# A change to a kernel

A Trainium2 kernel in Tile. Each change is traced through the code before it is run; then its result is given, and at the end why.

## The inputs

From the reference program:

~~~python
D_MODEL = 1024
BATCH = 1
SEQ = 1024
DEPTH = 2
CTX_LEN = 256
GRID_W = 64
CHUNK = 64
EPS = 1e-6
MLSTM_HEAD_DIM = 128
MLSTM_WIDTH = D_MODEL // 2
MLSTM_HEADS = MLSTM_WIDTH // MLSTM_HEAD_DIM
S5_WIDTH = D_MODEL - MLSTM_WIDTH
S5_GROUP = 16
S5_GROUPS = S5_WIDTH // S5_GROUP
S5_STATE = 64
GDN_HEAD_DIM = 128
GDN_WIDTH = D_MODEL
GDN_HEADS = GDN_WIDTH // GDN_HEAD_DIM
FFN_HIDDEN = ((8 * D_MODEL + 3 * 256 - 1) // (3 * 256)) * 256
EVEN_IN = 4 * MLSTM_WIDTH + 4 * MLSTM_HEADS + S5_WIDTH
ODD_IN = 4 * GDN_WIDTH + 4 * GDN_HEADS
kernel_name = "hybrid_mlstm_s5_gdn_prefix_dit"
~~~

The reference program's inputs, by name, type and shape:

~~~text
x: float32 [1, 1024, 1024]
c: float32 [1, 1024]
ctx: float32 [1, 256, 1024]
c_ctx: float32 [1024]
ada_w: float32 [2, 1024, 6144]
ada_b: float32 [2, 6144]
norm1_w: float32 [2, 1024]
norm2_w: float32 [2, 1024]
ffn_w1: float32 [2, 1024, 2816]
ffn_w3: float32 [2, 1024, 2816]
ffn_w2: float32 [2, 2816, 1024]
final_norm_w: float32 [1024]
ev_w_in: float32 [1, 1024, 2576]
ev_i_bias: float32 [1, 2, 4]
ev_f_bias: float32 [1, 2, 4]
ev_head_norm_w: float32 [1, 512]
ev_lam_re: float32 [1, 2, 32, 64]
ev_lam_im: float32 [1, 2, 32, 64]
ev_log_dt: float32 [1, 2, 32]
ev_b_re: float32 [1, 2, 32, 64, 16]
ev_b_im: float32 [1, 2, 32, 64, 16]
ev_c_re: float32 [1, 2, 32, 16, 64]
ev_c_im: float32 [1, 2, 32, 16, 64]
ev_d: float32 [1, 512]
ev_w_glu: float32 [1, 512, 1024]
ev_w_out: float32 [1, 1024, 1024]
od_w_in: float32 [1, 1024, 4128]
od_conv_w: float32 [1, 3, 3, 1, 3072]
od_a_log: float32 [1, 2, 8]
od_dt_bias: float32 [1, 2, 8]
od_head_norm_w: float32 [1, 1024]
od_w_out: float32 [1, 1024, 1024]
~~~

## The kernel

This version passes the check below. Parts that the changes do not touch are left out, as marked.

~~~python
from contextlib import ExitStack
import concourse.bass as bass
import concourse.tile as tile
from concourse import mybir
F32 = mybir.dt.float32
F32R = mybir.dt.float32r
BF16 = mybir.dt.bfloat16
I32 = mybir.dt.int32
AF = mybir.ActivationFunctionType
ALU = mybir.AluOpType
AX = mybir.AxisListType
PSUM = bass.MemoryType.PSUM
DRAM = bass.MemoryType.DRAM
P = 128
D = 1024
KB = D // P
NCTX = 256
NLAT = 1024
T = NCTX + NLAT
NCH = T // P
CHUNKS = [(0, 256), (256, 512), (768, 512)]
EPS = 1e-6
BIG = -1.0e30
# ... lines 24 to 30 stand in the diff
    def __init__(self, tc, ins, out, dumps=None, stop=None):
        self.tc = tc
        self.nc = tc.nc
        self.ins = ins
        self.out = out
        self.dumps = dumps or {}
        self.stop = stop
    def dump(self, name, ap):
        if name in self.dumps:
            self.nc.sync.dma_start(out=self.dumps[name], in_=ap)
    def pool(self, name, bufs=1, space=None, st=None, other=False):
        if other:
            self.tc.swap_default_side()
            try:
                return self.pool(name, bufs, space, st)
            finally:
                self.tc.swap_default_side()
        kw = {} if space is None else {"space": space}
        if space is not DRAM:
            kw["reuse_waits"] = "tile"
        return (st or self.ctx).enter_context(self.tc.tile_pool(name=name, bufs=bufs, **kw))
# ... lines 52 to 60 left out
        self.ones = c.tile([P, P], F32, name="ones")
        nc.vector.memset(self.ones, 1.0)
    def rsqrt(self, out, v, pool, shape, iters=3):
        nc = self.nc
        t = pool.tile(shape, I32, name="rs_i")
        nc.vector.tensor_scalar(out=t, in0=v.bitcast(I32), scalar1=1, scalar2=None,
                                op0=ALU.logical_shift_right)
        nc.vector.tensor_scalar(out=out.bitcast(I32), in0=t, scalar1=-1.0, scalar2=float(0x5F3759DF),
                                op0=ALU.mult, op1=ALU.add)
        a = pool.tile(shape, F32, name="rs_a")
        for _ in range(iters):
# ... lines 72 to 90 stand in the diff
        mm = self.nc.tensor.matmul
        mm(ps, lh, rh, start=first, stop=False)
        mm(ps, lh, rl, start=False, stop=False)
        mm(ps, ll, rh, start=False, stop=last)
    def dense(self, w, rhs, kb, n, c0=0, order=None, mid=0):
        ps = self.psd.tile([P, 512], F32, name="pd")
        for j, k in enumerate(order or range(kb)):
            if mid and j == kb // 2:
                self.pull(mid)
            self.mm3(ps[:, :n], (w[0][:, k, c0:c0 + P], w[1][:, k, c0:c0 + P]), rhs(k), j == 0, j == kb - 1)
        return ps[:, :n]
    def cond_prepare(self):
        nc, ins = self.nc, self.ins
        with self.tc.tile_pool(name="cp", bufs=1) as cp:
# ... lines 105 to 108 left out
            nc.scalar.activation(out=th, in_=rows, func=AF.Tanh, scale=0.5)
            nc.vector.scalar_tensor_tensor(out=th, in0=th, scalar=1.0, in1=rows, op0=ALU.add, op1=ALU.mult)
            ps = self.psm.tile([P, 512], F32, name="c_ps", tag="pm")
# ... lines 112 to 117 left out
            for i in range(2):
                br = cp.tile([48, P], F32, name=f"b_rows{i}")
                nc.sync.dma_start(out=br, in_=ins["ada_b"][i].rearrange("(k p) -> k p", p=P))
                pb = self.psm.tile([P, 512], F32, name="b_ps", tag="pm")
# ... lines 122 to 129 left out
            pn = self.psm.tile([P, 512], F32, name="n_ps", tag="pm")
# ... lines 131 to 133 left out
            self.hnw = self.const.tile([P, 4], F32, name="hnw")
            nc.vector.tensor_scalar(out=self.hnw, in0=self.ncols[:, 32:36], scalar1=0.5, scalar2=None, op0=ALU.mult)
# ... lines 136 to 140 left out
    def cond_steps(self, i, m):
        nc = self.nc
        w = self.ins["ada_w"][i]
        ps = self.psm.tile([P, 512], F32, name="a_ps", tag="pm")
        for k in range(KB):
            raw = self.araw.tile([P, D], F32, name="a_raw")
            nc.sync.dma_start(out=raw, in_=w[k * P:(k + 1) * P, m * D:(m + 1) * D])
            for j in range(4):
                nc.tensor.matmul(ps[32 * j:32 * j + 32, :256], self.svec[:, k], raw[:, j * 256:(j + 1) * 256],
# ... lines 150 to 154 left out
        pt = self.psm.tile([P, 512], F32, name="a_pt", tag="pm")
# ... lines 156 to 170 left out
    def norm_rstd(self, ssum_cols, n, scale=1.0 / D):
        nc = self.nc
        v = self.small.tile([P, 16], F32, name="nv")
        nc.vector.tensor_scalar(out=v[:, :n], in0=ssum_cols, scalar1=scale, scalar2=EPS, op0=ALU.mult, op1=ALU.add)
# ... lines 175 to 182 left out
    def norm_feed(self, key, b, x, first=0, last=KB - 1):
        nc = self.nc
        n = x.shape[-1]
        if b == first:
# ... lines 187 to 197 left out
    def norm_sums(self, key, n):
        ps = self.psm.tile([P, 512], F32, name="ns_ps", tag="pm")
        for j in range(n // P):
            for k, t in enumerate(self.sums[key]):
                self.nc.tensor.matmul(ps[:, j:j + 1], t[:, j * P:(j + 1) * P], self.ones[:, 0:1], start=(k == 0), stop=(k == 1))
        return ps[:, :n // P]
    def acts(self, ci):
        n = CHUNKS[ci][1]
        return tuple(self.hy.tile([P, KB, n], F32R, name=f"h{p}{ci}") for p in "hl")
    def norm_part(self, i, s, ci, o, n, hs, rstd=None):
        nc = self.nc
        if rstd is None:
# ... lines 210 to 212 left out
        rb = self.psm.tile([P, 512], F32, name="nb_ps", tag="pm")[:, :n]
# ... lines 214 to 217 left out
        def low(b, tmp):
            nc.vector.scalar_tensor_tensor(out=hl[:, b], in0=tmp, scalar=self.mod[:, i, 24 * s + b, v:v + 1],
                                           in1=hh[:, b].bitcast(F32), op0=ALU.add, op1=ALU.subtract)
        last = None
        for b in range(KB):
# ... lines 223 to 226 left out
            if last is not None:
# ... lines 228 to 232 left out
    def pull(self, n=1):
        for _ in range(n):
            if next(self.side, self_end) is self_end:
# ... lines 236 to 240 left out
    def in_order(self):
        e = mybir.EngineType
        return self.tc.manual_schedule(engines={e.PE, e.Activation, e.DVE, e.Pool})
    def run(self):
        with ExitStack() as ctx:
# ... lines 246 to 248 left out
            self.psd = self.pool("psd", 4, PSUM)
            self.psm = self.pool("psm", 4, PSUM)
            self.wraw = self.pool("wraw", 2)
            self.wsp = self.pool("wsp", 2)
            self.w_lo_engine = self.nc.gpsimd
# ... lines 254 to 256 left out
    def load_x(self):
# ... lines 258 to 260 left out
        for ci, (t0, n) in enumerate(CHUNKS):
            xt = self.xp.tile([P, KB, n], F32, name=f"x{ci}")
            self.x.append(xt)
            src = self.ins["ctx"][0] if ci == 0 else self.ins["x"][0]
            r0 = 0 if ci == 0 else t0 - NCTX
            for j in range(n // P):
                raw = self.araw.tile([P, D], F32, name="a_raw")
                nc.sync.dma_start(out=raw, in_=src[r0 + j * P:r0 + (j + 1) * P, :])
                sq = self.araw.tile([P, D], BF16, name="xsq", bufs=1)
                ti = t0 // P + j
                nc.scalar.activation(out=sq, in_=raw, func=AF.Square, accum_out=self.ssq[:, ti:ti + 1])
# ... lines 272 to 326 left out
    def mlstm_gate_rows(self, hs, gp):
        nc, ins = self.nc, self.ins
        w_in = ins["ev_w_in"][0]
        raw = gp.tile([P, KB, 16], F32, name="wg_raw")
        nc.sync.dma_start(out=raw, in_=w_in[:, 2048:2064].rearrange("(k p) n -> p k n", p=P))
        hi, lo = (self.wsp.tile([P, KB * P], F32R, name=f"w_{x}").rearrange("p (k n) -> p k n", n=P) for x in ("hi", "lo"))
# ... lines 333 to 345 left out
        for ci, (t0, n) in enumerate(CHUNKS):
# ... lines 347 to 349 left out
    def mlstm_gates(self, gk):
# ... lines 351 to 353 left out
        gp = self.pool("mgt", 1, st=tmp)
        gt = gp.tile([P, NCH, 4, 4], F32, name="gtok")
        for c0 in range(0, NCH, 4):
# ... lines 357 to 397 left out
        for c0 in range(0, NCH, 4):
# ... lines 399 to 430 left out
        for c0 in range(0, NCH, 8):
# ... lines 432 to 438 left out
        psm = self.psm.tile([P, 512], F32, name="g_psm", tag="pm")
# ... lines 440 to 477 left out
        for c0, k in ((0, 4), (6, 4), (4, 2)):
# ... lines 479 to 504 left out
        h, c0, k = g
# ... lines 506 to 510 left out
        nc.scalar.copy(out=sst[:, :k * P], in_=pst[:, :k * P])
# ... lines 512 to 529 left out
        h, c0, k = g
# ... lines 531 to 567 left out
        h, c0, k = g
# ... lines 569 to 603 left out
    def take(gen, n):
        for _ in range(n):
            if next(gen, self_end) is self_end:
                return
            yield
    def run_pieces(self, *streams):
        with self.tc.manual_schedule(engines={mybir.EngineType.PE}):
            for _ in self.merge(streams):
                pass
# ... lines 613 to 622 left out
    def s5_poles(self, keep):
        nc, ins = self.nc, self.ins
# ... lines 625 to 630 left out
        with ExitStack() as s1:
# ... lines 632 to 651 left out
            kf, rr, po = new("kf"), new("rr"), new("po")
# ... lines 653 to 760 left out
        self.s5 = (pr, pi, npi, bb, ct)
    def s5_in_matrices(self, st):
# ... lines 763 to 765 left out
        for r in range(2):
            for a0 in range(0, 16, 4):
# ... lines 768 to 780 left out
                for a in range(0, 4, 2):
                    wt = p.tile([P, 2, 2, P], F32, name="s5_wt", bufs=2)
                    pb = self.psm.tile([P, 512], F32, name="s5_pb", tag="pm")
                    for i in range(4):
                        nc.tensor.transpose(pb[:, i * P:(i + 1) * P], w[i % 2][:, a + i // 2].rearrange("p q s -> p (q s)"), self.ident)
                    nc.scalar.copy(out=wt.rearrange("p a i n -> p (a i n)"), in_=pb)
                    nc.sync.dma_start(out=self.wb_dr[a0 + a:a0 + a + 2, :, r].rearrange("a p i n -> p a i n"), in_=wt)
                    yield
    def s5_out_matrices(self):
        nc = self.nc
        V = nc.vector
        pr, pi, npi, bb, ct = self.s5
        with ExitStack() as s1:
# ... lines 794 to 802 left out
            for q in range(4):
                kt = p.tile([P, 240], F32, name="s5_kt", bufs=2)
                for r in range(2):
# ... lines 806 to 813 left out
                    for ri, (b0, b1) in enumerate(((pr, npi), (npi, pr))):
# ... lines 815 to 817 left out
                        ett(o, x1, o, ALU.add if ri == 0 else ALU.subtract)
# ... lines 819 to 822 left out
                    pk = self.psm.tile([P, 512], F32, name="s5_pk", tag="pm")
# ... lines 824 to 830 left out
                    else:
                        V.tensor_copy(kt[:, 0:112], pk[:, 0:112])
                        mid = kt[:, 112:128]
                        V.tensor_tensor(out=mid, in0=mid, in1=pk[:, 112:128], op=ALU.add)
                        V.scalar_tensor_tensor(out=mid, in0=eye, scalar=self.ncols[:, 36 + q:37 + q], in1=mid, op0=ALU.mult, op1=ALU.add)
                        nc.sync.dma_start(out=tv[:, q], in_=bass.AP(kt.tensor, kt.offset, [kt.ap[0], [16, 8], [1, P]]))
                    yield
    def s5_inputs(self, hs, mp):
# ... lines 839 to 841 left out
        for ub in range(4):
            w = self.load_w(w_in, 0, KB, 2064 + ub * P)
            for ci, (t0, n) in enumerate(CHUNKS):
                ps = self.dense(w, lambda k: (hs[ci][0][:, k], hs[ci][1][:, k]), KB, n)
                ut = mp.tile([P, 512], F32, name="mp_t")[:, :n].rearrange("p (s c) -> p s c", s=8)
                nc.scalar.copy(out=ut[:, ::-1], in_=ps.rearrange("p (c s) -> p s c", s=8))
                nc.sync.dma_start(out=self.u_dr[ub * P:(ub + 1) * P, :, t0 // 8:(t0 + n) // 8], in_=ut)
# ... lines 849 to 853 left out
    def s5_states(self, sp, tp):
        nc, C = self.nc, self.C5
# ... lines 856 to 858 left out
        s5l = ExitStack()
        ld = self.pool("s5l", 2, st=s5l)
        for a in range(16):
# ... lines 862 to 864 left out
            wb = ld.tile([P, 2, 2, P], F32, name="s5_wb")
            nc.sync.dma_start(out=wb, in_=self.wb_dr[a])
            for r in range(2):
                ps = self.psm.tile([P, 512], F32, name="s5_ps", tag="pm")
                for ri in range(2):
                    for j in range(2):
                        nc.tensor.matmul(ps[64 * j:64 * j + 64, ri * C:(ri + 1) * C], wb[:, r, ri, 64 * j:64 * j + 64], u[:, j],
                                         start=True, stop=True)
                src = ps[:, :2 * C].rearrange("p (i c) -> p i c", i=2)
                if r == 0:
                    nc.scalar.copy(out=bst[:, :, a, 0, 1:1 + C], in_=src)
                else:
                    nc.scalar.copy(out=bst[:, :, a, 1, 0:32], in_=src[:, :, 0:32])
                    nc.scalar.copy(out=bst[:, :, a, 1, 33:33 + C - 32], in_=src[:, :, 32:C])
                yield
        s5l.close()
# ... lines 881 to 884 left out
        for i in range(1, C):
# ... lines 886 to 898 left out
    def s5_outputs(self, st):
        nc, C, bst = self.nc, self.C5, self.bst
        self.y_dr = self.dr.tile([8, 32, 16, C], F32, name="y5_dr")
        zl = self.pool("s5y", 2, st=st, other=True)
        for a in range(16):
# ... lines 904 to 911 left out
            ps = self.psd.tile([P, 512], F32, name="s5_py", tag="pd")
            for j in range(2):
                o = ps[:, j * C:(j + 1) * C]
# ... lines 915 to 917 left out
                mm(o, w[:, 0], bst[:, j, a, 0, 0:C], start=False, stop=False)
                mm(o[:, 0:32], w[:, 1], bst[:, j, a, 1, 1:33], start=False, stop=False)
                mm(o[:, 32:C], w[:, 1], bst[:, j, a, 1, 34:162], start=False, stop=True)
            n = 2 * C
            y = ps[:, :n]
            g1 = zl.tile([P, 2 * C], F32, name="s5_g1")
# ... lines 924 to 926 left out
            nc.scalar.activation(out=g1, in_=g1, func=AF.Tanh, scale=0.7978845608028654)
            nc.vector.scalar_tensor_tensor(out=g1, in0=g1, scalar=1.0, in1=y, op0=ALU.add, op1=ALU.mult)
            for j in range(2):
                nc.sync.dma_start(out=self.y_dr[:, 2 * a + j], in_=g1[:, j * C:(j + 1) * C])
            yield
    def entry(self):
# ... lines 933 to 935 left out
        hs = []
        nc = self.nc
        for ci, (t0, n) in enumerate(CHUNKS):
            rstd = self.norm_rstd(self.ssq[:, t0 // P:(t0 + n) // P], n // P)
            hs.append(self.acts(ci))
            for _ in self.norm_part(0, 0, ci, 0, n, hs[ci], rstd):
                pass
            nc.sync.dma_start(out=self.x_dr[:, :, t0:t0 + n].rearrange("k p t -> p k t"), in_=self.x[ci])
        return hs
    def mlstm_project(self, hs, mp):
        nc = self.nc
        w_in = self.ins["ev_w_in"][0]
        self.p_dr = self.dr.tile([16, P, T], F32, name="p_dr")
        for h in range(4):
            for i, (f, sc) in ((1, (AF.Copy, 128.0 ** -0.5)), (2, (AF.Copy, 1.0)), (0, (AF.Copy, 1.0)), (3, (AF.Tanh, 0.5))):
                w = self.load_w(w_in, 0, KB, i * 512 + h * P)
                for ci, (t0, n) in enumerate(CHUNKS):
                    ps = self.dense(w, lambda k: (hs[ci][0][:, k], hs[ci][1][:, k]), KB, n)
                    t = mp.tile([P, 512], F32, name="mp_t")[:, :n]
                    nc.scalar.activation(out=t, in_=ps, func=f, scale=sc)
                    nc.sync.dma_start(out=self.p_dr[4 * h + i, :, t0:t0 + n], in_=t)
                    yield
# ... lines 958 to 965 stand in the diff
            raw = gq.tile([P, 4, C], F32, name="glu_raw")
            nc.sync.dma_start(out=raw, in_=self.y_dr[t].rearrange("(k g) q c -> (g q) k c", k=4))
            o = slice(t * C, (t + 1) * C)
            nc.scalar.activation(out=yh[:, :, o], in_=raw, func=AF.Copy, scale=0.5)
# ... lines 970 to 1023 stand in the diff
        for ci in chunks:
            for d in range(half, KB):
                block(d, ws[d - half], ci, 1 if d == half else 2)
                self.pull(1 if d == half else 2)
            self.set_side(after(ci))
    def ffn_load(self, i, m):
        return [self.load_w(self.ins[w][i], 0, KB, m * P) for w in ("ffn_w1", "ffn_w3")]
    def ffn(self, i, chunks, hs, w0, st, cond, unit, after):
        nc, ins = self.nc, self.ins
        w2 = ins["ffn_w2"][i]
        G = 2 if i == 0 else 3
        nt = sum(CHUNKS[ci][1] for ci in chunks)
        gp = self.pool("fg", G + 1, st=st)
# ... lines 1037 to 1040 left out
        def up(m, w, mid=0):
            gh = gp.tile([P, nt], F32R, name="g_hi")
            gl = gp.tile([P, nt], F32R, name="g_lo")
            for ci in chunks:
                t0, n = CHUNKS[ci][0] - T + nt, CHUNKS[ci][1]
                rhs = lambda k: (hs[ci][0][:, k], hs[ci][1][:, k])
                p1 = self.dense(w[0], rhs, KB, n, mid=mid)
                self.pull(mid)
                p3 = self.dense(w[1], rhs, KB, n, mid=4 * mid)
                self.pull(5 * mid)
                th = self.ntmp.tile([P, 512], F32, name="ntmp")
                nc.scalar.activation(out=th[:, :n], in_=p1, func=AF.Tanh, scale=0.5)
                nc.vector.scalar_tensor_tensor(out=th[:, :n], in0=th[:, :n], scalar=1.0, in1=p1, op0=ALU.add, op1=ALU.mult)
                nc.vector.tensor_tensor(out=th[:, :n], in0=th[:, :n], in1=p3, op=ALU.mult)
                nc.scalar.activation(out=gh[:, t0:t0 + n], in_=th[:, :n], func=AF.Copy, scale=0.5)
                nc.vector.scalar_tensor_tensor(out=gl[:, t0:t0 + n], in0=th[:, :n], scalar=0.5, in1=gh[:, t0:t0 + n].bitcast(F32),
                                               op0=ALU.mult, op1=ALU.subtract)
            gates[m] = (gh, gl)
        def down_block(ms, w, d, c0, ci, o, n):
            t0 = CHUNKS[ci][0] - T + nt + o
            rhs = lambda k: (gates[ms[k]][0][:, t0:t0 + n], gates[ms[k]][1][:, t0:t0 + n])
            ps = self.dense(w, rhs, len(ms), n, c0)
# ... lines 1063 to 1065 left out
        def down(ms, last):
            load = lambda d0: self.load_w(w2, ms[0] * P, len(ms), d0 * P, n=nw * P, pool=wp if last and d0 >= 2 * nw else None)
            if not last:
                for d0 in range(0, KB, nw):
                    w = load(d0)
                    for d in range(nw):
                        for ci in chunks:
                            down_block(ms, w, d0 + d, d * P, ci, 0, CHUNKS[ci][1])
                return
            ws = [load(d0) for d0 in range(0, KB, nw)]
            self.order.enter_context(self.in_order())
            for ci in chunks:
                n = min(unit, CHUNKS[ci][1])
                for o in range(0, CHUNKS[ci][1], n):
                    for d in range(KB):
                        down_block(ms, ws[d // nw], d, d % nw * P, ci, o, n)
                        self.norm_feed((ci, o), d, self.x[ci][:, d, o:o + n])
                        self.pull((0, 1, 0, 1, 2, 2, 2, 2)[d])
                    self.set_side(after(ci, o, n))
        groups = [list(range(max(m, 0), m + G)) for m in range(nb % G - G if nb % G else 0, nb, G)]
        up(0, w0, 1)
        self.set_side(iter(()))
        self.order.close()
        def more(m):
            up(m, self.ffn_load(i, m))
            for _ in range(4):
                next(cond, None)
        for gi, ms in enumerate(groups):
            for m in ms[1:]:
                more(m)
            if gi + 1 < len(groups):
                more(groups[gi + 1][0])
            down(ms, gi + 1 == len(groups))
    def layer0(self):
        self.x_dr = self.dr.tile([KB, P, T], F32, name="x_dr")
        self.ydr = self.dr.tile([KB, P, T], F32, name="ydr")
# ... lines 1102 to 1108 stand in the diff
            self.s5k = self.pool("s5q", 1, st=sk)
            with ExitStack() as s1:
                self.xp = self.pool("xp", 1, st=s1)
                self.araw = self.pool("araw", 3, st=s1)
                self.ntmp = self.pool("ntmp", 2, st=s1)
                self.cond_prepare()
                self.s5_poles(mg)
                hs = self.entry()
            s5p = self.pool("s5s", 1, st=s5, other=True), self.pool("s5t", 2, st=s5, other=True)
            mp = self.pool("mp", 2, st=s0, other=True)
            gr = self.pool("mgr", 1, st=s0, other=True)
# ... lines 1120 to 1122 left out
            with ExitStack() as s1:
                self.run_pieces((self.s5_inputs(hs, mp), 12), (self.s5_in_matrices(s1), 16))
            self.run_pieces((rows, 3))
            self.run_pieces((self.take(proj, NP), NP), (self.s5_states(*s5p), 16))
            self.run_pieces((self.take(proj, 3), 3))
            self.run_pieces((self.take(proj, NQ), NQ), (self.s5_out_matrices(), 8))
            sk.close()
            self.run_pieces((self.take(proj, NR), NR), (self.mlstm_gates(mg), 9))
            self.araw = self.pool("araw", 4, st=s0)
            self.run_pieces((proj, 45 - NP - NQ - NR), (self.cond_many([(0, m) for m in range(2, 5)]), 24))
        with ExitStack() as s0:
            wp = self.pool("mh", 1, st=s0)
            dp = self.pool("mh2", 2, st=s0)
            sp = self.pool("mhs", 2, st=s0)
            heads = self.mlstm_outputs(dp, wp, sp)
            s5out = self.s5_outputs(s5)
# ... lines 1139 to 1157 stand in the diff
            return self.norm_part(i, 1, ci, 0, CHUNKS[ci][1], hs[ci])
# ... lines 1159 to 1165 stand in the diff
            self.ffn(i, chunks, hs, w0, s0, self.cond_many(cond), 512 if i == 0 else 256, lambda ci, o, n: after(ci, o, n, hn))
        return hn
    def layer1_norm(self, ci, o, n, hs):
        if o == 0:
            hs[ci] = self.acts(ci)
        yield from self.norm_part(1, 0, ci, o, n, hs[ci])
        if ci > 0:
            t0 = CHUNKS[ci][0] + o
            self.nc.sync.dma_start(out=self.x_dr[:, :, t0:t0 + n].rearrange("k p t -> p k t"), in_=self.x[ci][:, :, o:o + n])
    LCH = 8
    def odd_consts(self, c):
# ... lines 1177 to 1180 left out
        with ExitStack() as s1:
            t = self.pool("oct", 1, st=s1, other=True)
# ... lines 1183 to 1229 left out
    def gdn_gates(self, hs, gk):
        nc, ins = self.nc, self.ins
        tmp = ExitStack()
        gp = self.pool("dgt", 1, st=tmp, other=True)
        w_in = ins["od_w_in"][0]
        raw = gp.tile([P, KB, 32], F32, name="dg_raw")
        nc.sync.dma_start(out=raw, in_=w_in[:, 4096:4128].rearrange("(k p) n -> p k n", p=P))
        hi = gp.tile([P, KB, P], F32R, name="dg_hi")
        lo = gp.tile([P, KB, P], F32R, name="dg_lo")
        for w in (hi, lo):
            nc.vector.memset(w.bitcast(F32), 0.0)
        raw4 = raw.rearrange("p k (g h) -> p k g h", h=8)
        hi4 = hi.rearrange("p k (g x) -> p k g x", x=32)[:, :, :, 0:8]
        lo4 = lo.rearrange("p k (g x) -> p k g x", x=32)[:, :, :, 0:8]
        nc.vector.tensor_copy(hi4, raw4)
        nc.vector.tensor_tensor(out=lo4, in0=raw4, in1=hi4.bitcast(F32), op=ALU.subtract)
        bias = gp.tile([P, 1], F32, name="dg_bias")
# ... lines 1247 to 1249 left out
        grow = gp.tile([P, T], F32, name="dg_row")
        for ci, (t0, n) in enumerate(CHUNKS):
            ps = self.dense((hi, lo), lambda k: (hs[ci][0][:, k], hs[ci][1][:, k]), KB, n)
            nc.scalar.activation(out=grow[:, t0:t0 + n], in_=ps, func=AF.Identity, bias=bias)
        S = [P, 2, NCH, 8]
        gt = gp.tile([P, 4, NCH, 8], F32, name="dg_t")
        for c0 in range(0, NCH, 4):
            k = min(4, NCH - c0)
            pt = self.psm.tile([P, 512], F32, name="dg_pt", tag="pm")
# ... lines 1259 to 1262 left out
        ab = gp.tile([P, 4, NCH, 8], F32, name="dg_ab")
        nc.scalar.activation(out=ab, in_=gt, func=AF.Abs)
        nc.scalar.activation(out=ab, in_=ab, func=AF.Exp, scale=-1.0)
        nc.scalar.activation(out=ab, in_=ab, func=AF.Ln, bias=1.0)
        al = gp.tile([P, 2, 8], F32, name="dg_al")
# ... lines 1268 to 1270 left out
        g = gp.tile(S, F32, name="dg_g")
# ... lines 1272 to 1274 left out
        nc.vector.scalar_tensor_tensor(out=self.lnb.rearrange("p r c h -> p (r c h)"), in0=gt[:, 2:4].rearrange("p r c h -> p (r c h)"), scalar=0.0,
                                       in1=ab[:, 2:4].rearrange("p r c h -> p (r c h)"), op0=ALU.min, op1=ALU.subtract)
# ... lines 1277 to 1279 left out
        ps = self.psm.tile([P, 512], F32, name="dg_ps", tag="pm")
# ... lines 1281 to 1291 left out
        tmp.close()
    def conv_prepare(self, st):
# ... lines 1294 to 1296 left out
        with ExitStack() as s1:
# ... lines 1298 to 1300 left out
            pt = self.psm.tile([P, 512], F32, name="cv_pt", tag="pm")
# ... lines 1302 to 1312 left out
    def conv_input(self, hs, w, img, chunks, mid=0):
        nc = self.nc
        g, l = img
        for ci in chunks:
            t0, n = CHUNKS[ci]
            ps = self.dense(w, lambda k: (hs[ci][0][:, k], hs[ci][1][:, k]), KB, n, mid=mid)
            if ci == 0:
                nc.scalar.copy(out=l[:, 1:1 + NCTX], in_=ps)
            else:
                r0 = 1 + (t0 - NCTX) // 64
                nc.scalar.copy(out=g[:, r0:r0 + n // 64, 1:65], in_=ps.rearrange("p (r c) -> p r c", c=64))
            self.pull(mid)
    def conv_block(self, hs, w0, blk, out, with_ctx, pool):
# ... lines 1326 to 1328 left out
        if blk not in self.early:
            w = self.load_w(self.ins["od_w_in"][0], 0, KB, w0)
            self.conv_input(hs, w, img, (0, 1, 2) if with_ctx else (1, 2), mid=1)
# ... lines 1332 to 1335 left out
        nc.scalar.activation(out=al, in_=g[:, 1:17, 1:65], func=AF.Copy, scale=wc(4))
# ... lines 1337 to 1340 left out
        if with_ctx:
            ac = acc[:, 0:NCTX]
            nc.scalar.activation(out=ac, in_=l[:, 1:1 + NCTX], func=AF.Copy, scale=wc(4))
            for i in (3, 5):
                nc.vector.scalar_tensor_tensor(out=ac, in0=l[:, i - 3:i - 3 + NCTX], scalar=wc(i), in1=ac, op0=ALU.mult, op1=ALU.add)
        for t0 in range(0, off + NLAT, 512):
            n = min(512, off + NLAT - t0)
# ... lines 1348 to 1353 left out
        for c0 in range(0, nch, 4):
# ... lines 1355 to 1366 left out
    def gdn_gate(self, hs, h, qp):
        nc = self.nc
        w = self.load_w(self.ins["od_w_in"][0], 0, KB, 3 * D + h * P)
        for ci in (1, 2):
            t0, n = CHUNKS[ci]
# ... lines 1372 to 1433 left out
        for c0 in (2, 6):
# ... lines 1435 to 1445 left out
        for c0, k in ((0, 2), (2, 4), (6, 4)):
# ... lines 1447 to 1536 left out
    def gdn_inverse(self, h, t, dp, sp):
# ... lines 1538 to 1541 left out
        for c0, k in ((0, 2), (6, 4), (2, 4)):
# ... lines 1543 to 1545 left out
            for lv in range(2):
                if lv == 1:
# ... lines 1548 to 1555 left out
                    nc.scalar.copy(out=flat(r1), in_=pt[:, :k * P])
                    yield
                pw = self.psd.tile([P, 512], F32, name="e_pw", tag="pd")
# ... lines 1559 to 1561 left out
                nc.scalar.copy(out=flat(w1), in_=pw[:, :k * P])
                pp = self.psd.tile([P, 512], F32, name="e_pp", tag="pd")
# ... lines 1564 to 1571 left out
    def gdn_recur(self, h, t, pool, dp, sp):
# ... lines 1573 to 1578 left out
        acc = [self.psd.tile([P, 512], F32, name="e_acc", tag="pd") for _ in range(2)]
# ... lines 1580 to 1583 left out
        banks = lambda nm: [self.psm.tile([P, 512], F32, name=nm, tag="pm")[:, :P] for r in range(2)]
        for i in range(NCH):
# ... lines 1586 to 1589 left out
            else:
                pk, rr = banks("e_pk"), tiles("e_rr")
                for r, c in enumerate(cc):
                    nc.tensor.matmul(pk[r], kT[:, sl[r]], S[r], start=True, stop=True)
                for r, c in enumerate(cc):
                    nc.vector.scalar_tensor_tensor(out=rr[r], in0=pk[r], scalar=nE[:, r, c:c + 1], in1=vt[:, c], op0=ALU.mult, op1=ALU.add)
            pu, u, ud = banks("e_pu"), tiles("e_u"), tiles("e_ud")
            for r, c in enumerate(cc):
                nc.tensor.matmul(pu[r], Y[r][:, c], rr[r], start=True, stop=True)
            for r, c in enumerate(cc):
                if i < NCH - 1:
                    nc.scalar.activation(out=ud[r], in_=pu[r], func=AF.Copy, scale=self.gD[:, h, r, c:c + 1])
            for r, c in enumerate(cc):
                if c >= 2:
                    nc.scalar.copy(out=u[r], in_=pu[r])
            Sn = [None, None]
            if i < NCH - 1:
                ps, Sn = banks("e_ps"), tiles("e_S")
                for r, c in enumerate(cc):
                    nc.tensor.matmul(ps[r], kt[:, c], ud[r], start=True, stop=True)
                for r, c in enumerate(cc):
# ... lines 1611 to 1614 left out
            for r, c in enumerate(cc):
# ... lines 1616 to 1623 left out
        for a in (1, 0):
            nc.scalar.copy(out=o[:, 4 * a:4 * a + 4].rearrange("p c d -> p (c d)"), in_=acc[a])
# ... lines 1626 to 1628 left out
    def gdn_finish(self, h, t, sp):
# ... lines 1630 to 1632 left out
        for c0 in (4, 0):
# ... lines 1634 to 1643 left out
            pt = self.psd.tile([P, 512], F32, name="e_py", tag="pd")
# ... lines 1645 to 1649 left out
        nc.sync.dma_start(out=self.ydr[h, :, NCTX:], in_=z)
    def gdn_heads(self, pool, dp, sp):
        def drive(main, fill):
            while True:
                with self.tc.high_priority(offset=600):
                    if next(main, self_end) is self_end:
# ... lines 1656 to 1677 left out
    def layer1(self):
# ... lines 1679 to 1688 left out
        hs = self.hs
        s1 = ExitStack()
        self.conv_prepare(s1)
        self.early = (8, 0)
        w = [self.load_w(self.ins["od_w_in"][0], 0, KB, c0) for c0 in (D, 0)]
# ... lines 1694 to 1698 left out
        self.order.close()
        self.xst.close()
        with ExitStack() as s0:
            oc = self.pool("oc", 1, st=s0, other=True)
            gk = self.pool("dg", 1, st=s0, other=True)
            with s1:
# ... lines 1705 to 1712 left out
                order = ExitStack()
                for h in range(8):
                    if h == 0:
                        self.gdn_gates(hs, gk)
                        self.odd_consts(oc)
                        bp = self.pool("db", 1, st=s0, other=True)
                        self.base_prepare(bp)
                        order.enter_context(self.tc.manual_schedule(engines={mybir.EngineType.PE}))
# ... lines 1721 to 1723 left out
                self.set_side(iter(()))
                self.gdn_base(6, 2, bp)
                order.close()
            self.hst.close()
            with ExitStack() as s1:
                pool = self.pool("e1", 1, st=s1)
                dp = self.pool("e2", 2, st=s1)
                sp = self.pool("e3", 2, st=s1)
                self.c0 = pool.tile([P, NCH, 3, P], F32, name="e_c0")
                self.oz = pool.tile([P, 2, NCH, P], F32, name="e_oz")
# ... lines 1734 to 1748 stand in the diff
        rstd = self.norm_rstd(self.norm_sums((ci, o), n), n // P)
        for j in range(n // P):
            ot = self.fin.tile([P, D], F32, name="fin_o")
            for hf in range(2):
                pt = self.psm.tile([P, 512], F32, name="fin_ps", tag="pm")
                for b in range(4):
                    nc.tensor.transpose(pt[:, b * P:(b + 1) * P], xs[hf * 4 + b][:, j * P:(j + 1) * P], self.ident)
                nc.vector.scalar_tensor_tensor(out=ot[:, hf * 512:hf * 512 + 512], in0=pt, scalar=rstd[:, j:j + 1],
                                               in1=self.finw[:, hf * 512:hf * 512 + 512], op0=ALU.mult, op1=ALU.mult)
                yield
            r0 = CHUNKS[ci][0] + o - NCTX + j * P
            nc.sync.dma_start(out=self.out[0, r0:r0 + P, :], in_=ot)
# ... lines 1761 to 1764 left out
_INS = ["x", "c", "ctx", "c_ctx", "ada_w", "ada_b", "norm1_w", "norm2_w", "ffn_w1", "ffn_w3", "ffn_w2", "final_norm_w",
        "ev_w_in", "ev_i_bias", "ev_f_bias", "ev_head_norm_w", "ev_lam_re", "ev_lam_im", "ev_log_dt", "ev_b_re", "ev_b_im",
        "ev_c_re", "ev_c_im", "ev_d", "ev_w_glu", "ev_w_out", "od_w_in", "od_conv_w", "od_a_log", "od_dt_bias",
        "od_head_norm_w", "od_w_out"]
# ... lines 1769 to 1773 left out
    arrays, ins = {}, {}
# ... lines 1775 to 1777 left out
        ins[name] = nc.dram_tensor(f"in_{name}_dram", a.shape, mybir.dt.from_np(a.dtype), kind="ExternalInput").ap()
# ... lines 1779 to 1783 left out
~~~

## The check

Each version is built for the chip and then run in the instruction-level simulator with its race detector on. The run must end, and the outputs must be finite and agree with the reference within bounds. A version can fail by a data race, a semaphore race, a deadlock, NaN or inf, wrong values, a read of memory that it has not written, or a refusal by the build. The simulator fills memory that was never written with NaN and refuses most reads of bytes that still belong to an earlier tile. Tile gives a tile its slot at its first write; tiles of one tag take their slots in the order in which the code first writes them, while other ready work may be reordered; a deadlock over slots is found when the kernel is built.

## Change 1, to the kernel above

~~~diff
--- before.py
+++ after.py
@@ -24,7 +24,7 @@
 FFN = 2816
 HP = 400
 Y1, Y2, Y3, Y4, Y5 = 3, 4, 3, 1, 2
-N1, N2, N3, M1 = 25, 20, 95, 5
+N1, N2, N3, M1, M2 = 25, 20, 95, 5, 14
 NP, NQ, NR = 4, 10, 8
 self_end = object()
 class Kernel:
@@ -72,19 +72,18 @@
             nc.vector.tensor_tensor(out=a, in0=out, in1=out, op=ALU.mult)
             nc.vector.scalar_tensor_tensor(out=a, in0=a, scalar=-0.5, in1=v, op0=ALU.mult, op1=ALU.mult)
             nc.vector.scalar_tensor_tensor(out=out, in0=a, scalar=1.5, in1=out, op0=ALU.add, op1=ALU.mult)
-    def load_w(self, w, r0, kb, c0, n=P, scale=None, pool=None):
-        nc = self.nc
-        raw = self.wraw.tile([P, KB * P], F32, name="w_raw")[:, :kb * n].rearrange("p (k n) -> p k n", n=n)
-        nc.sync.dma_start(out=raw, in_=w[r0:r0 + kb * P, c0:c0 + n].rearrange("(k p) n -> p k n", p=P))
+    def load_w(self, w, r0, kb, cols, n=P, pool=None):
+        nc = self.nc
+        cols = cols if isinstance(cols, tuple) else (cols,)
+        m = n * len(cols)
+        raw = self.wraw.tile([P, KB * P], F32, name="w_raw")[:, :kb * m].rearrange("p (k n) -> p k n", n=m)
+        for j, c in enumerate(cols):
+            nc.sync.dma_start(out=raw[:, :, j * n:(j + 1) * n], in_=w[r0:r0 + kb * P, c:c + n].rearrange("(k p) n -> p k n", p=P))
         pool = pool or self.wsp
-        hi = pool.tile([P, KB * P], F32R, name="w_hi")[:, :kb * n].rearrange("p (k n) -> p k n", n=n)
-        lo = pool.tile([P, KB * P], F32R, name="w_lo")[:, :kb * n].rearrange("p (k n) -> p k n", n=n)
-        if scale is None:
-            nc.scalar.copy(out=hi, in_=raw)
-            self.w_lo_engine.tensor_tensor(out=lo, in0=raw, in1=hi.bitcast(F32), op=ALU.subtract)
-        else:
-            nc.scalar.activation(out=hi, in_=raw, func=AF.Copy, scale=scale)
-            nc.vector.scalar_tensor_tensor(out=lo, in0=raw, scalar=scale, in1=hi.bitcast(F32), op0=ALU.mult, op1=ALU.subtract)
+        hi = pool.tile([P, KB * P], F32R, name="w_hi")[:, :kb * m].rearrange("p (k n) -> p k n", n=m)
+        lo = pool.tile([P, KB * P], F32R, name="w_lo")[:, :kb * m].rearrange("p (k n) -> p k n", n=m)
+        nc.scalar.copy(out=hi, in_=raw)
+        self.w_lo_engine.tensor_tensor(out=lo, in0=raw, in1=hi.bitcast(F32), op=ALU.subtract)
         return hi, lo
     def mm3(self, ps, lhs, rhs, first, last):
         (lh, ll), (rh, rl) = lhs, rhs
@@ -958,8 +957,8 @@
     def s5_glu(self, st):
         nc, C = self.nc, self.C5
         wg = self.ins["ev_w_glu"][0]
-        gp = self.pool("glu", 1, st=st)
-        gq = self.pool("gluq", 2, st=st)
+        gp = self.pool("glu", 1, st=st, other=True)
+        gq = self.pool("gluq", 2, st=st, other=True)
         yh = gp.tile([P, 4, 8 * C], F32R, name="glu_h")
         yl = gp.tile([P, 4, 8 * C], F32R, name="glu_l")
         for t in range(8):
@@ -970,54 +969,69 @@
             nc.vector.scalar_tensor_tensor(out=yl[:, :, o], in0=raw, scalar=0.5, in1=yh[:, :, o].bitcast(F32), op0=ALU.mult, op1=ALU.subtract)
             yield
         for m in range(4):
-            wa = self.load_w(wg, 0, 4, m * P, scale=0.5)
-            wb = self.load_w(wg, 0, 4, 512 + m * P)
+            w = self.load_w(wg, 0, 4, (m * P, 512 + m * P))
             bo = gq.tile([P, C, 8], F32, name="glu_o")
             for s0, ns in ((0, 3), (3, 3), (6, 2)):
                 sl = slice(s0 * C, (s0 + ns) * C)
                 rhs = lambda k: (yh[:, k, sl], yl[:, k, sl])
-                pg = self.dense(wb, rhs, 4, ns * C)
+                pg = self.dense(w, rhs, 4, ns * C, P)
                 th = gq.tile([P, 3 * C], F32, name="glu_t")
                 nc.scalar.activation(out=th[:, :ns * C], in_=pg, func=AF.Tanh, scale=0.5)
-                pa = self.dense(wa, rhs, 4, ns * C)
+                pa = self.dense(w, rhs, 4, ns * C)
                 nc.vector.scalar_tensor_tensor(out=bo[:, :, s0:s0 + ns].rearrange("p c s -> p s c"), in0=th[:, :ns * C].rearrange("p (s c) -> p s c", c=C),
                                                scalar=1.0, in1=pa.rearrange("p (s c) -> p s c", c=C), op0=ALU.add, op1=ALU.mult)
+                if s0 == 6:
+                    nc.sync.dma_start(out=self.ydr[4 + m], in_=bo.rearrange("p c s -> p (c s)"))
                 yield
-            nc.sync.dma_start(out=self.ydr[4 + m], in_=bo.rearrange("p c s -> p (c s)"))
-    def out_proj(self, i, w_out, chunks, st, scale, first, after):
+    def open_y(self, chunks):
+        self.hst, self.yst = ExitStack(), ExitStack()
+        self.hy = self.pool("hy", 1, st=self.hst)
+        self.oq = self.pool("oq", 2, st=self.yst)
+        self.ys = {ci: self.acts(ci) for ci in chunks}
+    def load_y(self, k, scale):
+        nc = self.nc
+        for ci, (yh, yl) in self.ys.items():
+            t0, n = CHUNKS[ci]
+            raw = self.oq.tile([P, 512], F32, name="y_raw")
+            nc.sync.dma_start(out=raw[:, :n], in_=self.ydr[k, :, t0:t0 + n])
+            nc.scalar.activation(out=yh[:, k], in_=raw[:, :n], func=AF.Copy, scale=scale)
+            nc.vector.scalar_tensor_tensor(out=yl[:, k], in0=raw[:, :n], scalar=scale, in1=yh[:, k].bitcast(F32), op0=ALU.mult, op1=ALU.subtract)
+    def out_proj(self, i, w_out, chunks, st, first, after):
         nc = self.nc
         wr = self.pool("wr", KB // 2, st=st)
-        oq = self.pool("oq", 2, st=st)
-        ys = {}
+        ys = self.ys
         for ci in chunks:
-            t0, n = CHUNKS[ci]
-            yh, yl = ys[ci] = self.acts(ci)
-            for k in self.late:
-                raw = oq.tile([P, 512], F32, name="y_raw")
-                nc.sync.dma_start(out=raw[:, :n], in_=self.ydr[k, :, t0:t0 + n])
-                f = scale(k)
-                if f is None:
-                    nc.scalar.copy(out=yh[:, k], in_=raw[:, :n])
-                    nc.vector.tensor_tensor(out=yl[:, k], in0=raw[:, :n], in1=yh[:, k].bitcast(F32), op=ALU.subtract)
-                else:
-                    nc.scalar.activation(out=yh[:, k], in_=raw[:, :n], func=AF.Copy, scale=f)
-                    nc.vector.scalar_tensor_tensor(out=yl[:, k], in0=raw[:, :n], scalar=f, in1=yh[:, k].bitcast(F32), op0=ALU.mult, op1=ALU.subtract)
-        for ci in chunks:
-            t0, n = CHUNKS[ci]
-            x = self.x[ci] = self.xp.tile([P, KB, n], F32, name=f"x{ci}")
-            nc.sync.dma_start(out=x, in_=self.x_dr[:, :, t0:t0 + n].rearrange("k p t -> p k t"))
-        def block(d, w, ci, mid=0):
-            n = CHUNKS[ci][1]
-            ps = self.dense(w, lambda k: (ys[ci][0][:, k], ys[ci][1][:, k]), KB, n, order=self.late, mid=mid)
+            self.x[ci] = self.xp.tile([P, KB, CHUNKS[ci][1]], F32, name=f"x{ci}")
+        for d in range(0, KB, 2):
+            for ci in chunks:
+                t0, n = CHUNKS[ci]
+                nc.sync.dma_start(out=self.x[ci][:, d:d + 2], in_=self.x_dr[d:d + 2, :, t0:t0 + n].rearrange("k p t -> p k t"))
+        def update(d, ci, ps):
             g = self.mod[:, i, 16 + d, (1 if ci == 0 else 0):(2 if ci == 0 else 1)]
             xd = self.x[ci][:, d]
             nc.vector.scalar_tensor_tensor(out=xd, in0=ps, scalar=g, in1=xd, op0=ALU.mult, op1=ALU.add)
             self.norm_feed((ci, 0), d, xd)
+        def block(d, w, ci, mid=0):
+            update(d, ci, self.dense(w, lambda k: (ys[ci][0][:, k], ys[ci][1][:, k]), KB, CHUNKS[ci][1], mid=mid))
         half = KB // 2
-        for d in range(half):
-            w = self.load_w(w_out, 0, KB, d * P)
-            for ci in chunks:
-                block(d, w, ci)
+        with self.tc.manual_schedule(engines={mybir.EngineType.PE}):
+            ws = [self.load_w(w_out, 0, KB, d * P) for d in range(2)]
+            ps = {}
+            for ks in (range(KB - 1), (KB - 1,)):
+                for d, w in enumerate(ws):
+                    for ci in chunks:
+                        n = CHUNKS[ci][1]
+                        if (d, ci) not in ps:
+                            pool, tag = (self.psd, "pd") if len(ps) < 4 else (self.psm, "pm")
+                            ps[d, ci] = pool.tile([P, 512], F32, name="po", tag=tag)[:, :n]
+                        for k in ks:
+                            self.mm3(ps[d, ci], (w[0][:, k], w[1][:, k]), (ys[ci][0][:, k], ys[ci][1][:, k]), k == 0, k == KB - 1)
+                        if k == KB - 1:
+                            update(d, ci, ps[d, ci])
+            for d in range(2, half):
+                w = self.load_w(w_out, 0, KB, d * P)
+                for ci in chunks:
+                    block(d, w, ci)
         ws = [self.load_w(w_out, 0, KB, d * P, pool=wr) for d in range(half, KB)]
         first()
         self.order.enter_context(self.in_order())
@@ -1102,7 +1116,7 @@
         so = ExitStack()
         self.even_consts()
         mg = self.pool("mg", 1, st=so)
-        s5 = ExitStack()
+        s5, sg = ExitStack(), ExitStack()
         with ExitStack() as s0:
             sk = ExitStack()
             self.hy = self.pool("hp", 1, st=s0)
@@ -1139,19 +1153,24 @@
             self.run_pieces((self.take(heads, N1), N1), (self.take(s5out, M1), M1))
             self.run_pieces((self.take(heads, N2), N2), (s5out, 16 - M1))
             s5.close()
-            self.run_pieces((heads, N3), (self.s5_glu(s0), 13))
+            glu = self.s5_glu(sg)
+            self.run_pieces((heads, N3), (self.take(glu, M2), M2))
         so.close()
-        self.hst = ExitStack()
-        self.hs = self.out_ffn(0, self.ins["ev_w_out"][0], (0, 1, 2), lambda k: self.hnw[:, k:k + 1] if k < 4 else None,
-                               (0, 1, 2, 3, 4, 5, 6, 7), [(0, 5)] + [(1, m) for m in range(6)], self.layer1_norm)
-    def out_ffn(self, i, w_out, chunks, scale, late, cond, after):
-        self.hy = self.pool("hy", 1, st=self.hst)
+        self.open_y((0, 1, 2))
+        for h in range(4):
+            self.load_y(h, self.hnw[:, h:h + 1])
+        for m in range(4):
+            if 3 * m + 11 > M2:
+                self.run_pieces((self.take(glu, 3), 3))
+            self.load_y(4 + m, 0.5)
+        sg.close()
+        self.hs = self.out_ffn(0, self.ins["ev_w_out"][0], (0, 1, 2), [(0, 5)] + [(1, m) for m in range(6)], self.layer1_norm)
+    def out_ffn(self, i, w_out, chunks, cond, after):
         xst = self.xst = ExitStack()
         self.xp = self.pool("xp", 1, st=xst, other=True)
         self.nacc = self.pool("nacc", 3, st=xst, other=True)
         self.ntmp = self.pool("ntmp", 4, st=xst, other=True)
         self.sums = {}
-        self.late = late
         hs, hn = {}, {}
         def norm2(ci):
             hs[ci] = self.acts(ci)
@@ -1159,7 +1178,8 @@
         w0 = []
         self.order = ExitStack()
         with ExitStack() as s0:
-            self.out_proj(i, w_out, chunks, s0, scale, lambda: w0.extend(self.ffn_load(i, 0)), norm2)
+            self.out_proj(i, w_out, chunks, s0, lambda: w0.extend(self.ffn_load(i, 0)), norm2)
+        self.yst.close()
         with ExitStack() as s0:
             if cond:
                 self.araw = self.pool("araw", 2, st=s0, other=True)
@@ -1734,15 +1754,19 @@
                 nc.gpsimd.memset(self.c0, 0.0)
                 nc.gpsimd.memset(self.oz, 0.0)
                 self.gdn_heads(pool, dp, sp)
-        self.hst = ExitStack()
-        self.fin = self.pool("fin", 2, st=self.hst)
+        fst = ExitStack()
+        self.fin = self.pool("fin", 2, st=fst)
         self.finw = self.fin.tile([P, D], F32, name="fin_w", bufs=1)
         nc.sync.dma_start(out=self.finw, in_=self.ins["final_norm_w"].rearrange("(o n) -> o n", o=1).to_broadcast([P, D]))
-        self.out_ffn(1, self.ins["od_w_out"][0], (1, 2), lambda k: 0.5, tuple(range(KB)), [], self.final)
+        self.open_y((1, 2))
+        for k in range(KB):
+            self.load_y(k, 0.5)
+        self.out_ffn(1, self.ins["od_w_out"][0], (1, 2), [], self.final)
         self.set_side(iter(()))
         self.order.close()
         self.xst.close()
         self.hst.close()
+        fst.close()
     def final(self, ci, o, n, _):
         nc = self.nc
         xs = [self.x[ci][:, b, o:o + n] for b in range(KB)]
~~~

### Trace

1. The diff, hunk by hunk.
   - `M2` = 14 is added.
   - `load_w` takes a column or a tuple of columns, fills `w_raw` with one DMA per column block, and loses `scale`.
   - `s5_glu` moves `glu` and `gluq` to the other side, loads both weight halves in one call, drops the 0.5 on the first half, and issues the `ydr[4 + m]` store before the last yield of each m.
   - `open_y` and `load_y` are split from `out_proj` and `out_ffn`: pools `hy` (from `out_ffn`) and `oq`, tags `h{p}{ci}`, `y_raw`.
   - `out_proj` loads x in four pairs of rows per chunk and runs d = 0, 1 with k 0..6 first and k 7 afterwards, in six open PSUM tiles.
   - `layer0` takes 14 glu pieces with the heads and the rest between `load_y` calls; stacks `sg`, `yst`, `fst` are new.

2. Paired weights. `m = n * len(cols)` is 256 and kb is 4, so `[:, :kb * m]` is 1024 = KB * P columns, which exactly fills `w_raw`, `w_hi` and `w_lo`. The two DMAs write columns 0..127 and 128..255 of every k, so `nc.scalar.copy(out=hi, in_=raw)` reads only written bytes. For one column m = n, as before; the call in `down` with `n=nw * P` passes its arguments by a compatible signature. `dense(w, rhs, 4, ns * C, P)` reads columns 128..255, which hold columns 512 + m*P on, the old `wb`; `pa` takes c0 = 0, the old `wa`. GpSimd or VectorE subtracts SBUF operands only, so the removed branch brings in no illegal operand.

3. Is the dropped 0.5 restored exactly once? Earlier `wa` carried 0.5 and layer 0's scale was None for k >= 4. Now `bo` is twice as large and `self.load_y(4 + m, 0.5)` halves it, in both `yh` and `yl`. Heads 0..3 still use `self.hnw[:, h:h + 1]`, and layer 1 still uses 0.5 for every k. The product is unchanged.

4. Piece count. `s5_glu` yields 8 times for t, then 3 per m, which is 20. Fourteen pieces end with the third yield of m = 1. The store now stands under `if s0 == 6` before that yield, so `ydr[4]` and `ydr[5]` are issued. In the loop, 3m + 11 is 11, 14, 17, 20; only 17 and 20 exceed 14, so m = 2 and m = 3 each run three more pieces before their `load_y`. The total is 20, and every `ydr[4 + m]` store precedes its load in the code. `ydr` is a DRAM tile, so Tile orders the load after that store. At s0 == 6 all eight s columns of `bo` have been written: 0..2, 3..5, 6..7. The body of `merge` is left out; that it drains its streams rests on the same `take` use for `s5out` followed by `s5.close()`.

5. Can pools be released out of stack order? On the other side, `mp` and `mgr` go with the first `s0`, then `s5.close()` releases the S5 pools. The generator opens `glu` only at its first `next`, after that close. `sg.close()` precedes `xp`, `nacc`, `ntmp`. On the default side the mh pools close with `s0`, then `so.close()`, then `hy`, `oq`, then `wr` inside out_ffn's `s0`. Closing runs `wr`, `oq` by `self.yst.close()`, and `hy` later in `layer1`. In layer 1 `fin` lies beneath `hy`, and `hst` closes before `fst`. Both sides stay last-in first-out.

6. Space. During late glu, `hy` is 2 * 8 * 1280 * 4 = 81920 bytes, `oq` 4096, `glu` 2 * 20480 = 40960, `gluq` 2 * (2560 + 5120 + 1920) = 19200. In `out_proj` the same `hy` and `oq` meet `wr` at 32768, `xp` at 40960, `nacc` and `ntmp`, a larger sum whose members are the old ones. During the heads, the glu pools have the same sizes as before. The new peak lies beneath one that already fits.

7. Does `acts` reuse deadlock? `ys` takes `hh0` and the others with bufs 1, and `norm2` asks for the same tags. `load_y(0)` writes the first set before any `norm2` write. `after(ci)` comes only after chunk ci's d = 7 block has been written in the code, so the last readers of `ys[ci]` precede the first writer of `hs[ci]`. `y_raw` has two slots and each is consumed by its ACT and DVE instructions in the same trip, so neither tag waits on a later one.

8. Open PSUM tiles. With chunks 0, 1, 2 the order is (0,0), (0,1), (0,2), (1,0) in `psd` and (1,1), (1,2) in `psm`; for layer 1 four tiles fill `psd`. Does any instruction in the first pass need a fifth `psd` slot? No `dense` call occurs until d = 2, and by then k = 7 has closed (0,0) and `update` has read it. Glu's earlier tiles are read by ACT and DVE without needing a later matmul. `psm` keeps two slots spare.

9. Accumulation across the interruption. The Trainium skill's PSUM page states that a second starting matmul in the same bank and quadrant destroys an open group's bits. Each `po` tile is [P, 512] F32, one whole 2 KiB bank, and each group starts only at k == 0. The second pass uses k = 7, where `k == 0` is false and stop is true. After the first pass k is 6, so `if k == KB - 1` skips the partial read; after the second it runs once. `update` reads through DVE after the final matmul by tile dependency.

10. Weight slots. `ws` holds both `wsp` slots for both passes. The load for d = 2 waits on the k = 7 matmuls of d = 0, all earlier on PE; d = 3 likewise on d = 1. Nothing in the two passes needs a third slot, so the fixed PE order contains no cycle.

11. x loads. For d = 0, 2, 4, 6 rows d and d + 1 arrive for every chunk, covering all eight rows before `update` uses them. `x` may lie on released glu bytes; the loads are tracked against those tiles' releases. `norm_feed` still receives d in order 0..7 per chunk.

12. Forecast. No step leads to a fault. The riskiest access is the six sums held open while PE order is fixed; it closes by `if len(ps) < 4 else (self.psm, "pm")` with separate banks, and by k = 7 draining before `block` at d = 2. The second is the late `ydr` rows, closed by `if 3 * m + 11 > M2`. Residual doubt lies in left-out lines such as `merge`. The version is expected to pass.

Verdict before the run: it passes the check (chance of passing: 88 in 100).

### Result

The version passed the check.

## Why change 1 passed

A near version produced NaN or inf:

~~~text
NonfiniteError: ydr_83 has 32768 nan elements, 100%
~~~

From that version to this one:

~~~diff
--- before.py
+++ after.py
@@ -25,5 +25,5 @@
 HP = 400
 Y1, Y2, Y3, Y4, Y5 = 3, 4, 3, 1, 2
-N1, N2, N3, M1, M2 = 25, 20, 95, 5, 7
+N1, N2, N3, M1, M2 = 25, 20, 95, 5, 14
 NP, NQ, NR = 4, 10, 8
 self_end = object()
@@ -1161,5 +1161,5 @@
             self.load_y(h, self.hnw[:, h:h + 1])
         for m in range(4):
-            if 3 * m + 4 > M2:
+            if 3 * m + 11 > M2:
                 self.run_pieces((self.take(glu, 3), 3))
             self.load_y(4 + m, 0.5)
~~~

The rule comes from the code: `load_y(4 + m, ...)` may run only after the store of `ydr[4 + m]` has been issued, and `s5_glu` issues it in piece 8 + 3(m + 1) = 3m + 11. Eight yields come from t, then three per m, with the store under `if s0 == 6` before the last yield.

Here `M2` = 14 covers m = 0 (11) and m = 1 (14). The test `if 3 * m + 11 > M2` is false for both, then true at 17 and 20, so three pieces run before each of those loads and the total is 20.

The near version has `M2` = 7 and `3 * m + 4 > M2`. At m = 0 that is 4 > 7, false, so `load_y(4, 0.5)` is issued after only 7 pieces. Its ydr read precedes every glu store in program order; Tile has no earlier write to wait for. m = 1 gives 7 > 7, also false. Later runs bring the total only to 10 and 13, so `ydr[4]` is stored after its load and `ydr[5]` to `ydr[7]` never are.

The message fits: 32768 is 128 * 256, the chunk 0 slice of one ydr row. It names no k; row 4, the first such read, is likely.

On a chip. No chip run of this version is shown, and a pass in the simulator leaves that open.

The trace in hindsight. The forecast was right. Step 4 decided it: its piece count, 8 + 12 = 20, and the values 11, 14, 17, 20 recount correctly, and step 12 names the same guard, `if 3 * m + 11 > M2`, though only as the second risk. The space figures of step 6 also recount: 81920, 4096, 40960, 19200, 32768. Step 4 rested on the left-out body of `merge`, as it said, and step 6 on unprinted pools being unchanged; the pass settles both for the simulator and the build, along with the six open sums of steps 8 and 9.

To carry over. When a generator's work is split between an early batch and later catch-up runs, count its yields up to each store and check that the batch size and catch-up test together reach that count before each load of the stored row.
